# A change to a kernel

A Trainium2 kernel in raw Bass. Each change is traced through the code before it is run; then its result is given, and at the end why.

## The inputs

From the reference program:

~~~python
D_MODEL = 1024
BATCH = 1
SEQ = 128
DEPTH = 2
DEC_BATCH = 1
DEC_SEQ = 512
PAST_LEN = 128
GRID_W = 64
ATT_HEADS = 8
ATT_QK_DIM = 64
ATT_V_DIM = 2 * ATT_QK_DIM
ATT_QK_WIDTH = ATT_HEADS * 2 * ATT_QK_DIM
ATT_WIDTH = ATT_HEADS * ATT_V_DIM
ROPE_BASE = 10000.0
ROPE_AXIS_DIM = ATT_QK_DIM // 2
Q_BLOCK = 128
CONV_WIDTH = D_MODEL
CONV_K = 3
REC_HEADS = 8
REC_DK = 128
REC_DV = D_MODEL // REC_HEADS
REC_KW = REC_HEADS * REC_DK
REC_WIDTH = REC_HEADS * REC_DV
REC_CHUNK = 32
N_BRANCH = 3
PEER_HEADS = 8
PEER_N_KEYS = 128
PEER_N_EXPERTS = PEER_N_KEYS * PEER_N_KEYS
PEER_KEY_DIM = 256
PEER_HALF = PEER_KEY_DIM // 2
PEER_TOPK = 16
PEER_BLOCK = 128
LN_EPS = 1e-5
DEEPNORM_ALPHA = (2 * DEPTH) ** 0.25
DEEPNORM_BETA = (8 * DEPTH) ** -0.25
IN_SIZES = (ATT_QK_WIDTH, ATT_QK_WIDTH, ATT_WIDTH,
            CONV_WIDTH, CONV_WIDTH, CONV_WIDTH,
            REC_KW, REC_KW, REC_KW, REC_WIDTH, REC_WIDTH,
            N_BRANCH * D_MODEL)
W_IN_COLS = sum(IN_SIZES)
~~~

The reference program's inputs, by name, type and shape:

~~~text
x_prompt: float32 [1, 128, 1024]
x_sample: float32 [1, 512, 1024]
c: float32 [1, 1024]
cache_attn_k: float32 [1, 2, 128, 8, 128]
cache_attn_v: float32 [1, 2, 128, 8, 128]
state_hgrn: float32 [1, 2, 2, 8, 128, 128]
c_ctx: float32 [1024]
mod_w: float32 [2, 1024, 6144]
mod_b: float32 [2, 6144]
w_in: float32 [2, 1024, 14336]
attn_lambda: float32 [2, 4, 64]
attn_subln: float32 [2, 128]
conv_w: float32 [2, 3, 1024]
conv_b: float32 [2, 1024]
rec_lb: float32 [2, 2, 1024]
rec_norm: float32 [2, 128]
w_branch: float32 [2, 3, 1024, 1024]
w_out: float32 [2, 1024, 1024]
ln_g: float32 [2, 2, 1024]
ln_b: float32 [2, 2, 1024]
peer_wq: float32 [2, 1024, 2048]
peer_keys: float32 [2, 8, 2, 128, 128]
peer_u: float32 [2, 16384, 1024]
peer_v: float32 [2, 16384, 1024]
~~~

## The kernel

This version passes the check below. Parts that the changes do not touch are left out, as marked.

~~~python
import math
from contextlib import ExitStack, contextmanager
import numpy as np
import concourse.bass as bass
from concourse import mybir
F32 = mybir.dt.float32
F32R = mybir.dt.float32r
U32 = mybir.dt.uint32
ALU = mybir.AluOpType
ACT = mybir.ActivationFunctionType
AX = mybir.AxisListType
P = 128
# ... lines 13 to 17 left out
TOK = LAT + CTX
NB = TOK // P
CHUNK = 512
HALF = CHUNK // 2
HEADS = 8
# ... lines 23 to 31 left out
TINY = 2.0 ** -63
# ... lines 33 to 35 left out
ZQ, ZK, ZV, ZB, ZC, ZX, RQ, RFF, RFB, RI, RG, ZG = 0, 2, 4, 6, 8, 10, 12, 14, 16, 18, 20, 22
# ... lines 37 to 46 left out
def stage(nc, *names):
    with ExitStack() as ctx:
        sems = [ctx.enter_context(nc.semaphore(n)) for n in names]
# ... lines 50 to 52 left out
        with nc.Block(no_gpsimd_drain=True) as block:
            yield block, sems
# ... lines 55 to 57 left out
    def __init__(self, weights, act_split, channel_major, engine, evac, after_on=None, after=None, after_all=False):
        self.weights, self.act_split, self.channel_major = weights, act_split, channel_major
        self.engine, self.evac, self.after_on, self.after, self.after_all = engine, evac, after_on, after, after_all
# ... lines 61 to 83 left out
def projections(nc, name, jobs, ring, beside=None):
# ... lines 85 to 95 left out
    with ExitStack() as ctx:
# ... lines 97 to 99 left out
        with stage(nc, f"{name}_w0", f"{name}_w1", f"{name}_tile", f"{name}_free0", f"{name}_free1",
                   f"{name}_free2", f"{name}_free3", f"{name}_dve", f"{name}_act", f"{name}_high", f"{name}_low",
                   f"{name}_pool", f"{name}_turned",
                   *[f"{name}_first{i}" for i in range(PIECES)], *[f"{name}_{n}" for n in beside.names]) as (block, sems):
            w_loaded, tile_done, slot_free = sems[0:2], sems[2], sems[3:7]
            dve_steps, act_steps, high_done, low_done, pool_steps, turn_high = sems[7:13]
            first_loaded, beside.S = sems[13:13 + PIECES], sems[13 + PIECES:]
# ... lines 107 to 121 left out
            def _(sp):
                first = weighted[0].weights
                for p, (k0, k1) in enumerate(pieces(0)):
                    sp.dma_start(ring[0][:, k0:k1, 0:HALF], first[:, k0:k1, 0:HALF]).then_inc(first_loaded[p], 16)
                sp.dma_start(ring[0][:, :, HALF:], first[:, :, HALF:]).then_inc(w_loaded[0], 16)
                beside.load(sp)
                for c, job in enumerate(weighted[1:], 1):
                    if c >= 2:
                        sp.wait_ge(low_done, splits(2 * (c - 2) + 1))
                    sp.dma_start(ring[c % 2][:], job.weights).then_inc(w_loaded[c % 2], 16)
                beside.finish(sp)
            @block.tensor
            def _(pe):
                for t, (r, m) in enumerate(tiles):
# ... lines 136 to 146 left out
                    if m == 0 and i > 0:
                        pe.wait_ge(low_done, splits(i))
# ... lines 149 to 158 left out
                    for at, toks in spans:
                        for k in range(KT):
                            if t == 0 and at == 0:
                                for p, (k0, k1) in enumerate(pieces(0)):
                                    if k == k0:
                                        pe.wait_ge(low_done, p + 1)
                            for n, (w, x) in enumerate(((wh, xh), (wh, xl), (wl, xh))):
                                w_ap, x_ap = w[:, k, w_cols], x[:, k, toks]
                                lhs, rhs = (w_ap, x_ap) if job.channel_major else (x_ap, w_ap)
                                cols = TOK // 2 if job.channel_major else HALF
# ... lines 169 to 183 left out
            def _(act):
                def split(i):
                    for p, (k0, k1) in enumerate(pieces(i)):
# ... lines 187 to 190 left out
                        act.activation(w_high[i % 2][:, k0:k1, :], raw(i)[:, k0:k1, :], ACT.Copy).then_inc(high_done, 1)
# ... lines 192 to 210 left out
            def _(dve):
                def split(i):
                    for p, (k0, k1) in enumerate(pieces(i)):
                        dve.wait_ge(high_done, splits(i) if i else p + 1)
                        low_part(nc, w_low[i % 2][:, k0:k1, :], raw(i)[:, k0:k1, :], w_high[i % 2][:, k0:k1, :]).then_inc(low_done, 1)
# ... lines 216 to 238 left out
            def _(pool):
                beside.prepare(pool)
                step = Steps(pool, pool_steps)
                for t, (r, m) in enumerate(tiles):
                    job, e = runs[r]
                    if isinstance(job, Job) and job.after_on == "gpsimd":
                        pool.wait_ge(slot_free[t % 4], t // 4 + 1)
                        job.after(step, m, e)
MOD_CHUNKS = 6 * D // CHUNK
MOD_GROUPS = 4
class Modulation:
# ... lines 250 to 259 left out
    def load_small(self, sp, T, l, zeroed, small_in):
        sp.wait_ge(zeroed, 2)
# ... lines 262 to 273 left out
    def clear(self, pool, zeroed):
        self.nc.gpsimd.memset(self.rows[:], 0.0).then_inc(zeroed, 1)
        self.nc.gpsimd.memset(self.csilu[:], 0.0).then_inc(zeroed, 1)
    def add_bias(self, summed):
        for j in range(3):
            bank = self.rows[:, 4 * j:4 * j + 4, :].rearrange("p a n -> p (a n)")
            self.nc.vector.tensor_tensor(bank, self.psum[:, 512 * j:512 * (j + 1)], bank, ALU.add).then_inc(summed, 1)
# ... lines 281 to 287 left out
def modulation(nc, l, T, ring):
    with ExitStack() as ctx:
# ... lines 290 to 292 left out
        with stage(nc, *[f"mod_w{i}" for i in range(n)], "mod_zero", "mod_in", "mod_silu", "mod_tile", "mod_sum", "mod_out") as (block, sems):
            w_loaded, (zeroed, small_in, silu_done, tile_done, summed, rows_out) = sems[0:n], sems[n:]
            @block.sync
            def _(sp):
                for i in range(2):
                    sp.dma_start(bufs[i][:], mod_weights(T, l, i)).then_inc(w_loaded[i], 16)
                mod.load_small(sp, T, l, zeroed, small_in)
                for i in range(2, MOD_CHUNKS):
                    if i >= n:
                        sp.wait_ge(tile_done, i - n + 1)
                    sp.dma_start(bufs[i % n][:], mod_weights(T, l, i)).then_inc(w_loaded[i % n], 16)
                mod.store(sp, T, l, summed, rows_out)
            @block.gpsimd
            def _(pool):
                mod.clear(pool, zeroed)
            @block.scalar
            def _(act):
                mod.silu(act, small_in, silu_done)
            @block.tensor
            def _(pe):
                pe.wait_ge(silu_done, 1)
                for i in range(MOD_CHUNKS):
                    pe.wait_ge(w_loaded[i % n], 16 * (i // n + 1))
                    mod.multiply(i, bufs[i % n]).then_inc(tile_done, 1)
            @block.vector
            def _(dve):
                dve.wait_ge(tile_done, MOD_CHUNKS)
                mod.add_bias(summed)
def mod_row(T, l, cond, part):
    return T["mod_rows"][bass.ds(l, 1), cond, part * D:(part + 1) * D].to_broadcast([P, D])
def modulate_and_transpose(nc, l, T, x_src, h_split, ident, first_part):
    high, low = h_split
    with ExitStack() as ctx:
# ... lines 326 to 328 left out
        with stage(nc, "mt_x", "mt_vec_in", "mt_dve", "mt_tp", "mt_high", "mt_low") as (
                block, (x_in, vec_in, dve_steps, transposed, high_done, low_done)):
            @block.sync
            def _(sp):
                for cond in range(2):
                    for j in range(2):
                        sp.dma_start(vec[:, cond, j, :], mod_row(T, l, cond, first_part + j)).then_inc(vec_in, 16)
                for b in range(NB):
                    sp.dma_start(xb[b][:], x_src(b)).then_inc(x_in, 16)
            @block.vector
            def _(dve):
                step = Steps(dve, dve_steps)
                dve.wait_ge(vec_in, 64)
                dve.wait_ge(x_in, 16 * NB)
                step(nc.vector.tensor_scalar(vec[:, :, 1, :], vec[:, :, 1, :], 1.0, None, ALU.add))
                for b in range(NB + 1):
                    if b < NB:
                        cond = b // (NB - 1)
                        step(nc.vector.tensor_tensor(xb[b][:], xb[b][:], vec[:, cond, 1, :], ALU.mult))
                        step(nc.vector.tensor_tensor(xb[b][:], xb[b][:], vec[:, cond, 0, :], ALU.add))
                    if b > 0:
                        dve.wait_ge(high_done, b)
                        cols = slice((b - 1) * P, b * P)
                        low_part(nc, low[:, :, cols], psum[(b - 1) % 2][:].rearrange("p (k t) -> p k t", k=KT), high[:, :, cols]).then_inc(low_done, 1)
            @block.tensor
            def _(pe):
                for b in range(NB):
                    pe.wait_ge(dve_steps, 3 + 2 * b)
                    if b >= 2:
                        pe.wait_ge(low_done, b - 1)
                    for k in range(KT):
                        last = nc.tensor.transpose(psum[b % 2][:, k * P:(k + 1) * P], xb[b][:, k * P:(k + 1) * P], ident[:])
                    last.then_inc(transposed, 1)
            @block.scalar
            def _(act):
                for b in range(NB):
                    act.wait_ge(transposed, b + 1)
                    act.activation(high[:, :, b * P:(b + 1) * P],
                                   psum[b % 2][:].rearrange("p (k t) -> p k t", k=KT), ACT.Copy).then_inc(high_done, 1)
def merge_jobs(nc, l, T, branch, h_split, branch_split, sig, merged_t, merged_split=None):
# ... lines 369 to 385 left out
    gates = [Job(w_in(T, l, ZG + 2 * branch + c), h_split, True, "scalar", gate(c)) for c in range(2)]
# ... lines 387 to 405 left out
def conv_branch(nc, l, T, h_split, u, y, merged_t, ring):
    with ExitStack() as ctx:
        cw = ctx.enter_context(nc.sbuf_tensor("conv_w_sb", [P, KT, 4], F32))
        out_split = [ctx.enter_context(nc.sbuf_tensor(f"conv_out_{part}", [P, KT, TOK], F32R)) for part in ("high", "low")]
# ... lines 410 to 442 left out
        gates, products = merge_jobs(nc, l, T, 1, h_split, out_split, u[:, :, 0:TOK], merged_t)
# ... lines 444 to 446 left out
def attention(nc, l, T, h_split, o_tok, v_tok, ring, ident):
    with ExitStack() as ctx:
        def sb(name, shape):
            return ctx.enter_context(nc.sbuf_tensor(name, shape, F32))
# ... lines 451 to 464 left out
def attention_core(nc, l, T, q_t, k_t, v_tok, o_tok, ring, ident):
    BLOCKS, KEYS = NB, LAT + CTX
    UNITS = HEADS * BLOCKS
    with ExitStack() as ctx:
        def sb(name, shape):
            return ctx.enter_context(nc.sbuf_tensor(name, shape, F32))
# ... lines 471 to 486 left out
        ps_o = ctx.enter_context(nc.psum_tensor("att_ps_o", [P, 512], F32))
        def where(n):
            return n // BLOCKS, n % BLOCKS
# ... lines 490 to 494 left out
        with stage(nc, "ac_in", "ac_lam", "ac_lexp", "ac_rot", "ac_rotused", "ac_rope", "ac_staged", "ac_score", "ac_bias",
                   "ac_exp", "ac_mixed", "ac_tp", "ac_ptc", "ac_pv", "ac_out", "ac_dve", "ac_knt", "ac_kout") as (block, sems):
            (loaded, lam_sum, lam_exp, rot_done, rot_used, rope_steps, staged, scored, biased, exped, mixed, transposed,
             pt_ready, pv_done, o_out, dve_steps, kn_done, k_out) = sems
            @block.sync
            def _(sp):
                one = bass.ds(l, 1)
                for dst, src in ((rot[:], T["rot"]), (cos, T["cos"]), (sin, T["sin"]),
                                 (kc, T["kc"][one].rearrange("a p h j -> (a p) h j")), (v_old, T["vc"][one].rearrange("a p n -> (a p) n")), (lam0[:], T["lam0"]),
                                 (lam_in[:], T["lam"][one].rearrange("a x d -> a (x d)").to_broadcast([P, 4 * QK]).rearrange("p (x d) -> p x d", x=4))):
                    sp.dma_start(dst, src).then_inc(loaded, 16)
                sp.dma_start(T["new_v"][one].rearrange("a p n -> (a p) n"), v_tok[:, NB - 1, :]).then_inc(k_out, 16)
                sp.wait_ge(kn_done, HEADS)
                sp.dma_start(T["new_k"][one].rearrange("a p n -> (a p) n"), k_new).then_inc(k_out, 16)
                sp.wait_ge(k_out, 32)
# ... lines 510 to 564 left out
            def _(pool):
                pool.wait_ge(loaded, 16 * 7)
                step = Steps(pool, rope_steps)
                for h in range(HEADS):
                    j = h % 2
                    if h >= 2:
                        pool.wait_ge(pv_done, BLOCKS * (h - 1))
                    for x, (src, dst) in enumerate(((q_t, qs[j]), (k_t, ks[j]))):
                        step(nc.gpsimd.tensor_tensor(dst[:, 0:LAT], src[:, h, 0:LAT], cos, ALU.mult))
                        pool.wait_ge(rot_used, 2 * h + x + 1)
                        step(nc.gpsimd.tensor_tensor(dst[:, 0:LAT], dst[:, 0:LAT], rotated[x][:], ALU.add))
                    step(nc.gpsimd.tensor_copy(qs[j][:, LAT:TOK], q_t[:, h, LAT:TOK]))
                    step(nc.gpsimd.tensor_copy(ks[j][:, KEYS:KEYS + CTX], k_t[:, h, LAT:TOK]))
                    nc.gpsimd.tensor_copy(ks[j][:, LAT:KEYS], kc[:, h, :]).then_inc(staged, 1)
            @block.scalar
            def _(act):
                def exps(n):
                    w = width(n)
                    for m in range(2):
                        act.wait_ge(biased, 2 * n + m + 1)
                        act.activation(prob[n % 2][:, m, 0:w], ps_s[:, m, 0:w], ACT.Exp, bias=bias[:, n % 2, m:m + 1], scale=-1.0,
                                       accum_out=rs[:, n % 2, m:m + 1]).then_inc(exped, 1)
                def take(n):
                    w = width(n)
                    act.wait_ge(transposed, n + 1)
                    if n >= 2:
                        act.wait_ge(pv_done, n - 1)
                    act.activation(prob_t[n % 2][:, 0:w], ps_t[:, 0:w], ACT.Copy).then_inc(pt_ready, 1)
                act.wait_ge(lam_sum, 1)
                act.activation(lam[:, 2:4], lam[:, 0:2], ACT.Exp).then_inc(lam_exp, 1)
                exps(0)
                for n in range(UNITS):
                    if n + 1 < UNITS:
                        exps(n + 1)
                    take(n)
            @block.vector
            def _(dve):
# ... lines 602 to 610 left out
                def mix(n):
# ... lines 612 to 617 left out
                    V.scalar_tensor_tensor(pr[:, 0, 0:w], pr[:, 1, 0:w], ratio[:, n % 2:n % 2 + 1], pr[:, 0, 0:w], ALU.mult, ALU.add).then_inc(mixed, 1)
                def store(n):
                    h, u = where(n)
                    dve.wait_ge(pv_done, n + 1)
                    if u == 0:
                        V.tensor_copy(k_new[:, h * P:(h + 1) * P], ps_o[:, P:2 * P]).then_inc(kn_done, 1)
                    V.tensor_scalar(o_tok[:, u, h * P:(h + 1) * P], ps_o[:, 0:P], ri[:, n % 2, 0:1], None, ALU.mult).then_inc(o_out, 1)
# ... lines 625 to 628 left out
                V.tensor_reduce(lam[:, 0:2], lam_pr[:], AX.X, ALU.add).then_inc(lam_sum, 1)
# ... lines 630 to 643 left out
class NormBeside(Beside):
    names = ("column", "ms", "root", "ready")
    def __init__(self, nc, ctx, name, o_tok, scratch, weight, factor):
        def sb(n, shape):
            return ctx.enter_context(nc.sbuf_tensor(f"{name}_{n}", shape, F32))
        self.nc, self.o_tok, self.scratch, self.weight, self.factor = nc, o_tok, scratch, weight, factor
# ... lines 650 to 658 left out
    def vector_first(self, dve, step):
        V, ms_done, root_done = self.nc.vector, self.S[1], self.S[2]
# ... lines 661 to 663 left out
        V.tensor_scalar(self.ms[:], self.ms[:], 1.0 / P, EPS, ALU.mult, ALU.add).then_inc(ms_done, 1)
# ... lines 665 to 691 left out
def recurrent_branch(nc, l, T, h_split, q_t, o_tok, kk, ring, ident):
    with ExitStack() as ctx:
# ... lines 694 to 702 left out
        for d, first in enumerate((RFF, RFB)):
# ... lines 704 to 722 left out
            scan(nc, l, T, d, q_t, i_tok, kk, o_tok, ring, ident)
def recurrent_out(nc, l, T, h_split, o_tok, sig, merged_t, ring, ident):
    with ExitStack() as ctx:
        branch_split = [ctx.enter_context(nc.sbuf_tensor(f"rec_out_{part}", [P, KT, TOK], F32R)) for part in ("high", "low")]
        gate = merged_t[:].rearrange("p k t -> p (k t)").rearrange("p (b n) -> p b n", b=NB)
        beside = NormBeside(nc, ctx, "recm", o_tok, sig.rearrange("p k t -> p (k t)")[:, 0:D],
# ... lines 729 to 733 left out
        def times_gate(c):
            def after(step, m, half):
                for j in range(2):
                    h = 4 * c + 2 * half + j
                    at = slice(h * P, (h + 1) * P)
                    last = nc.vector.scalar_tensor_tensor(o_tok[:, m, at], o_tok[:, m, at], beside.rstd[:, m * HEADS + h:m * HEADS + h + 1],
# ... lines 740 to 744 left out
        gates, products = merge_jobs(nc, l, T, 2, h_split, branch_split, sig, merged_t)
        turn = Turn(o_tok, branch_split, beside.column[:, 0:1], ident)
        projections(nc, "recm", jobs + [gates[0], turn, gates[1]] + products, ring, beside)
class MixerEnd(AttentionBeside):
# ... lines 749 to 753 left out
    def finish(self, sp):
# ... lines 755 to 761 left out
        for i in range(2):
            sp.wait_ge(self.low_done, self.split_of(self.output + i))
            sp.dma_start(self.ring[i][:], self.mod_rows(i)).then_inc(done, 16)
        sp.wait_ge(done, 16 * (NB + 2))
def attention_out(nc, l, T, h_split, o_tok, sig, merged_t, y_tok, x_tok, rows, ring, ident):
    with ExitStack() as ctx:
        branch_split = [ctx.enter_context(nc.sbuf_tensor(f"att_out_{part}", [P, KT, TOK], F32R)) for part in ("high", "low")]
        scratch = sig[:, KT // 2:, :].rearrange("p k t -> p (k t)")[:, 0:D]
        beside = MixerEnd(nc, ctx, "attm", o_tok, scratch, T["subln"][bass.ds(l, 1), :].rearrange("a p -> p a"),
                          T["lam_keep"][bass.ds(l, 1)].rearrange("a p n -> (a p) n"))
        gates, products = merge_jobs(nc, l, T, 0, h_split, branch_split, sig, merged_t, h_split)
        turn = Turn(o_tok, branch_split, beside.column[:, 0:1], ident)
        gate = o_tok[:, 0:2, :]
        def evac(c):
            def f(eng, ps, m, step, half):
                cols = half_cols(c, half)
                if c == 0 and half == 0 and m == 0:
                    eng.wait_ge(beside.S[4], 32)
                return nc.vector.tensor_tensor(y_tok[:, m, cols], ps[:, 0:HALF], gate[:, m // (NB - 1), cols], ALU.mult)
# ... lines 781 to 785 left out
        projections(nc, "attm", [gates[0], turn, gates[1]] + products + out, ring, beside)
def prepare(nc, T, ident):
    with ExitStack() as ctx:
        def sb(name, shape):
            return ctx.enter_context(nc.sbuf_tensor(name, shape, F32))
        lb_in, rows = sb("lb_in", [2, DEPTH, D]), sb("lb_out", [2, DEPTH, 2, D])
        top, total, sel = sb("lb_top", [2, 1, D]), sb("lb_total", [2, D]), sb("lb_sel", [2, DEPTH])
        with stage(nc, "pre_in", "pre_lb", "pre_exp", "pre_dve", "pre_rows", "pre_out") as (
                block, (copied, lb_loaded, exped, dve_steps, rows_done, lb_out)):
            @block.sync
            def _(sp):
                sp.dma_start(lb_in[:], T["rec_lb"].rearrange("j d n -> d j n")).then_inc(lb_loaded, 16)
                sp.dma_start(sel[:], T["sel"][0:2, :]).then_inc(lb_loaded, 16)
                for dst, src in ((T["x_rows"][0:LAT, :], T["x_sample"]), (T["x_rows"][LAT:TOK, :], T["x_prompt"]), (ident[:], T["ident"])):
                    sp.dma_start(dst, src).then_inc(copied, 16)
                sp.wait_ge(rows_done, 1)
                sp.dma_start(T["lb_rows"].rearrange("d l a n -> d (l a n)"), rows[:].rearrange("p l a n -> p (l a n)")).then_inc(lb_out, 16)
                sp.wait_ge(lb_out, 16)
                sp.wait_ge(copied, 48)
            @block.scalar
            def _(act):
                act.wait_ge(dve_steps, 2)
                act.activation(lb_in[:], lb_in[:], ACT.Exp).then_inc(exped, 1)
            @block.vector
            def _(dve):
                step = Steps(dve, dve_steps)
                dve.wait_ge(lb_loaded, 32)
                step(nc.vector.tensor_tensor(top[:, 0, :], lb_in[:, 0, :], lb_in[:, 1, :], ALU.max))
                step(nc.vector.tensor_tensor(lb_in[:], lb_in[:], top[:].to_broadcast([2, DEPTH, D]), ALU.subtract))
                dve.wait_ge(exped, 1)
                step(nc.vector.tensor_tensor(total[:], lb_in[:, 0, :], lb_in[:, 1, :], ALU.add))
                step(nc.vector.reciprocal(total[:], total[:]))
                step(nc.vector.tensor_tensor(total[:], lb_in[:, 1, :], total[:], ALU.mult))
                for j in range(DEPTH):
                    step(nc.vector.tensor_scalar(rows[:, j, 0, :], total[:], sel[:, j:j + 1], None, ALU.mult))
                    last = nc.vector.tensor_scalar(rows[:, j, 1, :], rows[:, j, 0, :], -1.0, 1.0, ALU.mult, ALU.add)
                last.then_inc(rows_done, 1)
def scan(nc, l, T, d, q_t, i_tok, kk, o_tok, ring, ident):
    blocks = list(range(NB)) if d == 0 else list(range(NB - 1, -1, -1))
    G = HEADS // 2
    W = G * P
    UNITS, GROUPS = NB * HEADS, NB * HEADS // G
# ... lines 828 to 833 left out
    with ExitStack() as ctx:
        def sb(name, shape, dt=F32):
            return ctx.enter_context(nc.sbuf_tensor(f"scan{d}_{name}", shape, dt))
# ... lines 837 to 841 left out
        lf = sb("lf", [P, W])
# ... lines 843 to 849 left out
        ps_o = [ctx.enter_context(nc.psum_tensor(f"scan{d}_ps_o{j}", [P, 512], F32)) for j in range(2)]
        def cols(t, h, n=1):
            return t[:, h * P:(h + n) * P]
        def where(n):
            return blocks[n // HEADS], n % HEADS
        def group(t, g):
            return t[:, blocks[g // 2], (g % 2) * W:(g % 2 + 1) * W]
        def span_item(n):
            return 1 + n + min((n + G - 1) // G, GROUPS - 1)
# ... lines 859 to 867 stand in the diff
                sp.dma_start(xs[0][:], T["levels"][d].rearrange("p a t -> p (a t)")).then_inc(loaded, 16)
                sp.dma_start(cols(xs[1], 0), T["suffix"][d]).then_inc(loaded, 16)
                sp.dma_start(cmask[:], T["cmask"][d]).then_inc(loaded, 16)
                sp.dma_start(bmask[:], T["bmask"]).then_inc(loaded, 16)
                sp.dma_start(state[:], T["state"][one, d].rearrange("a p n -> (a p) n")).then_inc(loaded, 16)
                sp.wait_ge(s_done, (blocks.index(CTX_BLOCK) + 1) * HEADS)
                sp.dma_start(T["new_state"][one, d].rearrange("a p n -> (a p) n"), state_ctx[:]).then_inc(s_out, 16)
                sp.wait_ge(s_out, 16)
            @block.tensor
            def _(pe):
                def turn(g):
# ... lines 879 to 884 stand in the diff
                        nc.tensor.matmul(ps[:, 0:W], suffix[:], lfp[g % 2][:], start=m == 0, stop=m == 1)
                    for h in range(G):
                        last = nc.tensor.transpose(ps[:, 512 + h * P:512 + (h + 1) * P], cols(group(kk, g), h), ident[:])
                    last.then_inc(spans, 1)
                def span_sums(n):
                    x, g = span_item(n), n // G
                    if x >= 2:
                        pe.wait_ge(exped, x - 1)
                    for c in (0, 512):
                        for m, lfp in enumerate((lf_high, lf_low)):
                            last = nc.tensor.matmul(ps_d[x % 2][:, c:c + 512], cols(lfp[g % 2], n % G), levels[:, c:c + 512], start=m == 0, stop=m == 1)
                    last.then_inc(spans, 1)
                def ahead(n):
                    if n < UNITS:
                        span_sums(n)
                        if n % G == 0 and n // G + 1 < GROUPS:
                            turn(n // G + 1)
                def pairs(n):
                    b, h = where(n)
                    g, hg = n // G, n % G
                    x, a_ps = xs[n % 4], ps_a[n % 2]
                    pe.wait_ge(x_done, n + 1)
                    if n >= 2:
                        pe.wait_ge(w_done, n - 1)
# ... lines 909 to 918 left out
                        piece(CW + t * SUB, SUB, x, 5 * P + s * SUB, x, 5 * P + t * SUB, s)
                    for s in (2 * lower, 2 * lower + 1):
                        last = piece(CW + 2 * upper * SUB, 2 * SUB, x, 6 * P + s * SUB, x, 6 * P + 2 * upper * SUB, s)
                    last.then_inc(a_done, 1)
                def outputs(n):
                    b, h = where(n)
                    g, hg = n // G, n % G
                    o, s = cols(ps_o[n % 2], 0), cols(ps_o[n % 2], 1)
                    pe.wait_ge(w_done, n + 1)
# ... lines 928 to 933 stand in the diff
                    if latent:
                        if n >= HEADS:
                            pe.wait_ge(s_done, n - HEADS + 1)
                        nc.tensor.matmul(o, cols(xs[n % 4], LEVELS), cols(state, h), start=False, stop=True)
                    nc.tensor.matmul(s, cols(k_dec[g % 3], hg), values, start=True, stop=True).then_inc(o_done, 1)
                pe.wait_ge(loaded, 16 * 5)
                pe.wait_ge(zeroed, 2)
                pe.wait_ge(cast, 2)
                turn(0)
                ahead(0)
                ahead(1)
                for n in range(UNITS):
                    pairs(n)
                    ahead(n + 2)
# ... lines 948 to 955 stand in the diff
                    act.wait_ge(ln_done, g + 1)
                    if g >= 2:
                        act.wait_ge(spans, span_item(G * (g - 1) - 1) + 1)
                    act.activation(lf_high[g % 2][:], lf[:], ACT.Copy).then_inc(high_done, 1)
                def rests(g):
                    x = turn_item(g)
                    act.wait_ge(spans, x + 1)
                    if g >= 3:
                        act.wait_ge(o_done, G * (g - 2))
                    act.activation(k_dec[g % 3][:], ps_d[x % 2][:, 0:W], ACT.Exp).then_inc(turned, 1)
                    act.activation(k_tr[g % 3][:], ps_d[x % 2][:, 512:], ACT.Copy).then_inc(exped, 1)
                def side(g, first, last):
                    view = sides[g % 2].rearrange("p (h a t) -> p h a t", h=G, a=XW)
                    keys = k_tr[g % 3][:].rearrange("p (h t) -> p h t", h=G)
                    queries = q_t[:, (g % 2) * G:(g % 2 + 1) * G, blocks[g // 2] * P:(blocks[g // 2] + 1) * P]
                    if first == 0:
                        act.wait_ge(exped, turn_item(g) + 1)
                        if g >= 2:
                            act.wait_ge(x_done, G * (g - 1))
                    for i in range(first, last):
# ... lines 976 to 982 left out
                        copied = act.activation(out, src, ACT.Copy)
                    if last == 2 * LEVELS + 1:
                        copied.then_inc(sides_done, 1)
                def exps(n):
                    x = span_item(n)
                    act.wait_ge(spans, x + 1)
                    if n >= 4:
                        act.wait_ge(o_done, n - 3)
                    act.activation(xs[n % 4][:], ps_d[x % 2][:], ACT.Exp).then_inc(exped, 1)
                nc.scalar.preload_act_table_set("natural_log_exp_and_others")
                act.wait_ge(loaded, 16 * 5)
                act.activation(levels[:], xs[0][:], ACT.Copy).then_inc(cast, 1)
                act.activation(suffix[:], cols(xs[1], 0), ACT.Copy).then_inc(cast, 1)
                act.wait_ge(cast, 2)
                logs(0)
                logs(1)
                rests(0)
# ... lines 1000 to 1005 stand in the diff
                            rests(g + 1)
                            side(g + 1, 0, 2)
                        elif n % G == 1:
                            side(g + 1, 2, 7)
                        elif n % G == 2:
                            side(g + 1, 7, 11)
                            if g + 2 < GROUPS:
# ... lines 1013 to 1032 stand in the diff
                    x = xs[n % 4]
                    dve.wait_ge(exped, span_item(n) + 1)
                    dve.wait_ge(sides_done, g + 1)
                    step(V.tensor_copy(decay[:, n % 8:n % 8 + 1], x[:, LEVELS * P + edge:LEVELS * P + edge + 1]))
                    V.tensor_tensor(x[:], x[:], sides[g % 2][:, hg * XW * P:(hg + 1) * XW * P], ALU.mult).then_inc(x_done, 1)
                def assemble(n):
                    a_ps = ps_a[n % 2]
                    dve.wait_ge(a_done, n + 1)
                    step(V.tensor_tensor(part[:], a_ps[:, 0:CW], cmask[:], ALU.mult))
                    step(V.tensor_reduce(summed[:], part[:].rearrange("p (a c) -> p c a", a=COMPS), AX.X, ALU.add))
                    step(V.tensor_tensor(spread[:].rearrange("p (s c) -> p s c", c=SUB), summed[:].unsqueeze(1).to_broadcast([P, P // SUB, SUB]),
                                         bmask[:], ALU.mult))
                    if n >= 2:
                        dve.wait_ge(o_done, n - 1)
                    V.tensor_tensor(weights[n % 2][:], spread[:], a_ps[:, CW:CW + P], ALU.add).then_inc(w_done, 1)
                def carry(n):
                    b, h = where(n)
# ... lines 1050 to 1058 stand in the diff
                    else:
# ... lines 1060 to 1070 stand in the diff
                times(1)
                for n in range(UNITS):
                    if n + 2 < UNITS:
                        times(n + 2)
                    if n % G == 0 and n // G + 1 < GROUPS:
                        decayed(n // G + 1)
# ... lines 1077 to 1084 stand in the diff
def residual_norm(nc, l, T, name, which, y_tok, x_tok, x_from, h_tok, gate_part, x_to):
    with ExitStack() as ctx:
        def sb(n, shape):
            return ctx.enter_context(nc.sbuf_tensor(f"{name}_{n}", shape, F32))
        gb = sb("gb", [P, 2, D])
        vec = sb("vec", [P, 2, 2, D]) if h_tok is not None else None
        scale = sb("ysc", [P, 2, D]) if gate_part is not None else None
        stats, mv, root, nbias = sb("stats", [P, NB, 12]), sb("mv", [P, NB, 2]), sb("root", [P, NB]), sb("nb", [P, NB])
        with stage(nc, f"{name}_in", f"{name}_dve", f"{name}_var", f"{name}_root", f"{name}_xd", f"{name}_out") as (
                block, (loaded, dve_steps, var_done, root_done, x_done, stored)):
            n_in = 2 + (NB if x_from is not None else 0) + (4 if h_tok is not None else 0) + (2 if gate_part is not None else 0)
            @block.sync
            def _(sp):
                one = bass.ds(l, 1)
                sp.dma_start(gb[:, 0, :], T["ln_g"][one, which, :].to_broadcast([P, D])).then_inc(loaded, 16)
                sp.dma_start(gb[:, 1, :], T["ln_b"][one, which, :].to_broadcast([P, D])).then_inc(loaded, 16)
                if x_from is not None:
                    for b in range(NB):
                        sp.dma_start(x_tok[:, b, :], x_from(b)).then_inc(loaded, 16)
                if h_tok is not None:
                    for cond in range(2):
                        for j in range(2):
                            sp.dma_start(vec[:, cond, j, :], mod_row(T, l, cond, 3 + j)).then_inc(loaded, 16)
                if scale is not None:
                    for cond in range(2):
                        sp.dma_start(scale[:, cond, :], mod_row(T, l, cond, gate_part)).then_inc(loaded, 16)
                if x_to is not None:
                    for b in range(NB):
                        sp.wait_ge(x_done, b + 1)
                        sp.dma_start(x_to(b), x_tok[:, b, :]).then_inc(stored, 16)
                    sp.wait_ge(stored, 16 * NB)
            @block.scalar
            def _(act):
                act.wait_ge(var_done, 1)
                act.activation(root[:], mv[:, :, 1], ACT.Sqrt).then_inc(root_done, 1)
            @block.vector
            def _(dve):
                step = Steps(dve, dve_steps)
                dve.wait_ge(loaded, 16 * n_in)
                if vec is not None:
                    step(nc.vector.tensor_scalar(vec[:, :, 1, :], vec[:, :, 1, :], 1.0, None, ALU.add))
                for b in range(NB):
                    if scale is not None:
                        step(nc.vector.tensor_tensor(y_tok[:, b, :], y_tok[:, b, :], scale[:, b // (NB - 1), :], ALU.mult))
                    step(nc.vector.scalar_tensor_tensor(x_tok[:, b, :], x_tok[:, b, :], ALPHA, y_tok[:, b, :], ALU.mult, ALU.add))
# ... lines 1130 to 1132 left out
                nc.vector.tensor_scalar(mv[:, :, 1], mv[:, :, 1], EPS, None, ALU.add).then_inc(var_done, 1)
                dve.wait_ge(root_done, 1)
                step(nc.vector.reciprocal(root[:], root[:]))
                for b in range(NB):
# ... lines 1137 to 1139 left out
                    nc.vector.tensor_tensor(x, x, gb[:, 1, :], ALU.add).then_inc(x_done, 1)
                    if h_tok is not None:
                        cond = b // (NB - 1)
                        dve.wait_ge(x_done, b + 1)
                        step(nc.vector.tensor_tensor(h_tok[:, b, :], x, vec[:, cond, 1, :], ALU.mult))
                        step(nc.vector.tensor_tensor(h_tok[:, b, :], h_tok[:, b, :], vec[:, cond, 0, :], ALU.add))
def first_norm(nc, l, T, y_tok, x_tok, gb, early, h_tok, h_split, x_to, ring, ident):
    high, low = h_split
    after = bass.ds(l + 1, 1)
    with ExitStack() as ctx:
        def sb(n, shape):
            return ctx.enter_context(nc.sbuf_tensor(f"ln1_{n}", shape, F32))
# ... lines 1152 to 1156 left out
        with stage(nc, "ln1_w0", "ln1_w1", "ln1_w2", "ln1_w3", "ln1_vec", "ln1_dve", "ln1_var", "ln1_rt", "ln1_xd", "ln1_hd", "ln1_out",
                   "ln1_tp", "ln1_high", "ln1_low", "ln1_zero", "ln1_small", "ln1_silu", "ln1_tile", "ln1_sum", "ln1_rows") as (block, sems):
            w_loaded = sems[0:4]
            vec_in, dve_steps, var_done, root_done, x_done, h_done, stored, transposed, high_done, low_done = sems[4:14]
            zeroed, small_in, silu_done, tile_done, summed, rows_out = sems[14:]
            @block.sync
            def _(sp):
                for cond in range(2):
                    for j in range(2):
                        sp.dma_start(vec[:, cond, j, :], mod_row(T, l, cond, 3 + j)).then_inc(vec_in, 16)
                for j, row in enumerate(("ln_g", "ln_b")):
                    sp.dma_start(gb[:, j, :], T[row][bass.ds(l, 1), 0, :].to_broadcast([P, D])).then_inc(vec_in, 16)
                mod.load_small(sp, T, after, zeroed, small_in)
                for i in range(2, MOD_CHUNKS):
                    if i >= 4:
                        sp.wait_ge(tile_done, i - 3)
                    sp.dma_start(bufs[i % 4][:], mod_weights(T, after, i)).then_inc(w_loaded[i % 4], 16)
                mod.store(sp, T, after, summed, rows_out)
            @block.gpsimd
            def _(pool):
                mod.clear(pool, zeroed)
            @block.tensor
            def _(pe):
# ... lines 1180 to 1183 left out
                def turn(b):
                    pe.wait_ge(h_done, b + 1)
                    if b >= 2:
                        pe.wait_ge(low_done, b - 1)
# ... lines 1188 to 1199 left out
            def _(act):
                mod.silu(act, small_in, silu_done)
                act.wait_ge(var_done, 1)
                act.activation(root[:], mv[:, :, 1], ACT.Sqrt).then_inc(root_done, 1)
                for b in range(NB):
                    act.wait_ge(x_done, b + 1)
                    act.dma_start(x_to(b), x_tok[:, b, :]).then_inc(stored, 16)
                    act.wait_ge(transposed, b + 1)
                    act.activation(high[:, :, b * P:(b + 1) * P], psum[b % 2][:].rearrange("p (k t) -> p k t", k=KT),
                                   ACT.Copy).then_inc(high_done, 1)
                act.wait_ge(stored, 16 * NB)
            @block.vector
            def _(dve):
                step = Steps(dve, dve_steps)
                V = nc.vector
                def low_of(b):
                    cols = slice(b * P, (b + 1) * P)
                    dve.wait_ge(high_done, b + 1)
                    low_part(nc, low[:, :, cols], psum[b % 2][:].rearrange("p (k t) -> p k t", k=KT), high[:, :, cols]).then_inc(low_done, 1)
# ... lines 1219 to 1224 left out
                V.tensor_scalar(mv[:, :, 1], mv[:, :, 1], EPS, None, ALU.add).then_inc(var_done, 1)
# ... lines 1226 to 1229 left out
                for b in range(NB):
                    x, h, cond = x_tok[:, b, :], h_tok[:, b, :], b // (NB - 1)
                    step(V.scalar_tensor_tensor(x, x, mv[:, b, 0:1], gb[:, 0, :], ALU.subtract, ALU.mult))
                    V.scalar_tensor_tensor(x, x, root[:, b:b + 1], gb[:, 1, :], ALU.mult, ALU.add).then_inc(x_done, 1)
                    dve.wait_ge(x_done, b + 1)
                    step(V.tensor_tensor(h, x, vec[:, cond, 1, :], ALU.mult))
                    V.tensor_tensor(h, h, vec[:, cond, 0, :], ALU.add).then_inc(h_done, 1)
# ... lines 1237 to 1241 left out
def experts(nc, l, T, h_split, h_tok, y_tok, early, small, ident, u_in, v_in, ring):
    units = NB * PH
    with ExitStack() as ctx:
        def sb(name, shape, dt=F32):
            return ctx.enter_context(nc.sbuf_tensor(name, shape, dt))
# ... lines 1247 to 1278 left out
        def where(n):
            return n // NB, n % NB
# ... lines 1281 to 1283 left out
        with stage(nc, "ex_in", "ex_wraw", "ex_high", "ex_low", "ex_asked", "ex_turned", "ex_scored", "ex_udone", "ex_vdone", "ex_gelu",
                   "ex_wgt", "ex_diagd", "ex_yout", "ex_going", "ex_dve", "ex_routed", "ex_recip", "ex_picking", "ex_listed", "ex_rows") as (block, sems):
            (loaded, raw_in, high_done, low_done, asked, turned, scored, u_used, v_used, gelu_done,
             w_ready, diag_ready, y_out, going, dve_steps, routed, recip_done, picking, listed, rows_ready) = sems
            @block.sync
            def _(sp):
                def weights(h):
                    if h:
                        sp.wait_ge(low_done, h)
                    sp.dma_start(raw, T["peer_wq"][bass.ds(l, 1), h // 2].rearrange("a p k n -> (a p) k n")[
                        :, :, (h % 2) * HALF:(h % 2 + 1) * HALF]).then_inc(raw_in, 16)
                weights(0)
                sp.dma_start(keys, T["peer_keys"][bass.ds(l, 1)].rearrange("a p s n -> (a p) s n")).then_inc(loaded, 16)
                sp.dma_start(iota[:], T["iota"]).then_inc(loaded, 16)
                sp.dma_start(base[:], T["base"]).then_inc(loaded, 16)
                for h in range(1, PH):
                    weights(h)
# ... lines 1301 to 1323 left out
            def _(dve):
                V = nc.vector
                def choose(n):
# ... lines 1327 to 1363 left out
                    V.tensor_scalar(index[n % 4][:], num[:, 0], base[:, bass.ds(l, 1)], None, ALU.add).then_inc(routed, 1)
                    assert step.n == CHOICE_STEPS, step.n
                def low(h):
                    dve.wait_ge(high_done, h + 1)
                    low_part(nc, w_low[h % 2][:], raw, w_high[h % 2][:]).then_inc(low_done, 1)
                def gather_sum(n):
# ... lines 1370 to 1373 left out
                    else:
                        V.tensor_tensor(y_tok[:, b, :], y_tok[:, b, :], ps_y[n % 2][:], ALU.add).then_inc(y_out, 1)
# ... lines 1376 to 1380 left out
                for n in range(units):
                    h, b = where(n)
                    dve.wait_ge(rows_ready, n + 1)
                    for s in range(TOPK):
                        row = u_row[s % U_SLOTS]
                        dve.wait_ge(u_in[s % U_SLOTS], (l * units + n) * 32 + 16 * (s // U_SLOTS + 1))
                        V.tensor_tensor_reduce(out=row, in0=row, in1=ps_h[:], scale=1.0, scalar=0.0, op0=ALU.mult,
                                               op1=ALU.add, accum_out=dot[n % 2][:, s:s + 1]).then_inc(u_used, 1)
# ... lines 1389 to 1400 left out
            def _(act):
                def high(h):
# ... lines 1403 to 1405 left out
                    act.activation(w_high[h % 2][:], raw, ACT.Copy).then_inc(high_done, 1)
                def turn(n):
# ... lines 1408 to 1413 left out
                    act.activation(q_t[job % 2][:, :, 0:width], ps_q[:, :, 0:width], ACT.Copy).then_inc(turned, 1)
                def rows_of(n):
                    act.activation(ps_h[:], h_tok[:, where(n)[1], :], ACT.Copy).then_inc(rows_ready, 1)
# ... lines 1417 to 1421 left out
                for n in range(units):
# ... lines 1423 to 1430 left out
                    for s in range(TOPK):
                        if TOPK * n + s >= DIAGS:
                            act.wait_ge(v_used, TOPK * n + s + 1 - DIAGS)
                        act.activation(diag[s % DIAGS], ident[:], ACT.Copy, scale=wgt[n % 2][:, s:s + 1]).then_inc(diag_ready, 1)
# ... lines 1435 to 1441 left out
            def _(pe):
                def ask(n):
# ... lines 1444 to 1446 left out
                    pe.wait_ge(low_done, h + 1)
# ... lines 1448 to 1493 left out
        def _(sp):
            for dst, src in pairs:
                sp.dma_start(dst, src).then_inc(done, 16)
            sp.wait_ge(done, 16 * len(pairs))
def trunk(nc, T, depth=DEPTH, stop=None):
    with ExitStack() as ctx:
        def sb(name, shape, dt=F32):
            return ctx.enter_context(nc.sbuf_tensor(name, shape, dt))
# ... lines 1502 to 1615 left out
~~~

## The check

Each version is built for the chip and then run in the instruction-level simulator with its race detector on. The run must end, and the outputs must be finite and agree with the reference within bounds. A version can fail by a data race, a semaphore race, a deadlock, NaN or inf, wrong values, a read of memory that it has not written, or a refusal by the build. The simulator fills memory that was never written with NaN and refuses most reads of bytes that still belong to an earlier tile.

## Change 1, to the kernel above

~~~diff
--- before.py
+++ after.py
@@ -859,9 +859,10 @@
         def turn_item(g):
             return span_item(G * (g - 1)) + 1 if g else 0
         with stage(nc, "sc_in", "sc_cast", "sc_gate", "sc_ln", "sc_high", "sc_low", "sc_span", "sc_exped", "sc_turned", "sc_kdec",
-                   "sc_side", "sc_x", "sc_zero", "sc_a", "sc_w", "sc_o", "sc_state", "sc_dve", "sc_out") as (block, sems):
+                   "sc_side", "sc_x", "sc_zero", "sc_a", "sc_w", "sc_o", "sc_state", "sc_dve", "sc_out",
+                   "sc_rest", "sc_taken") as (block, sems):
             (loaded, cast, gate_ready, ln_done, high_done, low_done, spans, exped, turned, kdec_done,
-             sides_done, x_done, zeroed, a_done, w_done, o_done, s_done, dve_steps, s_out) = sems
+             sides_done, x_done, zeroed, a_done, w_done, o_done, s_done, dve_steps, s_out, rest_ready, o_taken) = sems
             @block.sync
             def _(sp):
                 one = bass.ds(l, 1)
@@ -879,6 +880,7 @@
                     x = turn_item(g)
                     ps = ps_d[x % 2]
                     pe.wait_ge(low_done, g + 1)
+                    pe.wait_ge(rest_ready, g + 1)
                     if x >= 2:
                         pe.wait_ge(exped, x - 1)
                     for m, lfp in enumerate((lf_high, lf_low)):
@@ -928,6 +930,8 @@
                     pe.wait_ge(kdec_done, g + 1)
                     if n >= 2:
                         pe.wait_ge(s_done, n - 1)
+                        if d == 0:
+                            pe.wait_ge(o_taken, n - 1)
                     values = cols(i_tok[:, b, :], h)
                     latent = b != CTX_BLOCK
                     nc.tensor.matmul(o, weights[n % 2][:], values, start=True, stop=not latent)
@@ -948,8 +952,20 @@
                     if n:
                         outputs(n - 1)
                 outputs(UNITS - 1)
+            @block.gpsimd
+            def _(pool):
+                for g in range(GROUPS):
+                    if g:
+                        pool.wait_ge(low_done, g)
+                    nc.gpsimd.tensor_scalar(lf[:], group(kk, g), TINY, None, ALU.max).then_inc(gate_ready, 1)
+                    pool.wait_ge(gate_ready, g + 1)
+                    nc.gpsimd.tensor_scalar(group(kk, g), group(kk, g), -1.0, 1.0, ALU.mult, ALU.add).then_inc(rest_ready, 1)
             @block.scalar
             def _(act):
+                def take(n):
+                    b, h = where(n)
+                    act.wait_ge(o_done, n + 1)
+                    act.activation(cols(o_tok[:, b, :], h), cols(ps_o[n % 2], 0), ACT.Copy).then_inc(o_taken, 1)
                 def logs(g):
                     act.wait_ge(gate_ready, g + 1)
                     act.activation(lf[:], lf[:], ACT.Ln).then_inc(ln_done, 1)
@@ -1000,6 +1016,8 @@
                 side(0, 0, 2 * LEVELS + 1)
                 for n in range(UNITS):
                     g = n // G
+                    if d == 0 and n >= 4:
+                        take(n - 4)
                     exps(n)
                     if g + 1 < GROUPS:
                         if n % G == 0:
@@ -1013,20 +1031,19 @@
                                 logs(g + 2)
                         else:
                             side(g + 1, 11, 15)
+                if d == 0:
+                    for n in range(UNITS - 4, UNITS):
+                        take(n)
             @block.vector
             def _(dve):
                 step = Steps(dve, dve_steps)
                 V = nc.vector
-                def gates(g):
-                    if g:
-                        dve.wait_ge(low_done, g)
-                    V.tensor_scalar(lf[:], group(kk, g), TINY, None, ALU.max).then_inc(gate_ready, 1)
-                    step(V.tensor_scalar(group(kk, g), group(kk, g), -1.0, 1.0, ALU.mult, ALU.add))
                 def low(g):
                     dve.wait_ge(high_done, g + 1)
                     low_part(nc, lf_low[g % 2][:], lf[:], lf_high[g % 2][:]).then_inc(low_done, 1)
                 def decayed(g):
                     dve.wait_ge(turned, g + 1)
+                    dve.wait_ge(rest_ready, g + 1)
                     V.tensor_tensor(k_dec[g % 3][:], k_dec[g % 3][:], group(kk, g), ALU.mult).then_inc(kdec_done, 1)
                 def times(n):
                     g, hg = n // G, n % G
@@ -1050,9 +1067,7 @@
                     s = cols(ps_o[n % 2], 1)
                     dve.wait_ge(o_done, n + 1)
                     o = cols(o_tok[:, b, :], h)
-                    if d == 0:
-                        V.tensor_copy(o, cols(ps_o[n % 2], 0))
-                    else:
+                    if d == 1:
                         V.tensor_tensor(o, o, cols(ps_o[n % 2], 0), ALU.add)
                     if b == CTX_BLOCK:
                         V.tensor_copy(cols(state_ctx, h), s).then_inc(s_done, 1)
@@ -1060,11 +1075,8 @@
                         V.scalar_tensor_tensor(cols(state, h), cols(state, h), decay[:, n % 8:n % 8 + 1], s, ALU.mult, ALU.add).then_inc(s_done, 1)
                 for j in range(2):
                     V.memset(ps_a[j][:, CW:CW + P], 0.0).then_inc(zeroed, 1)
-                gates(0)
                 low(0)
-                gates(1)
                 low(1)
-                gates(2)
                 decayed(0)
                 dve.wait_ge(loaded, 16 * 5)
                 times(0)
@@ -1077,8 +1089,6 @@
                     if n % G == 1 and n // G + 2 < GROUPS:
                         low(n // G + 2)
                     assemble(n)
-                    if n % G == G - 1 and (n + 1) // G + 2 < GROUPS:
-                        gates((n + 1) // G + 2)
                     if n:
                         carry(n - 1)
                 carry(UNITS - 1)
~~~

### Trace

1. The diff, in order.
- Stage: adds semaphores `rest_ready` and `o_taken`.
- `turn(g)` on PE: adds a wait on `rest_ready`.
- `outputs(n)` on PE: adds a wait on `o_taken` when `d == 0`, n >= 2.
- New Pool block: writes `lf` and rewrites `group(kk, g)`, incrementing `gate_ready` and `rest_ready`.
- ACT: new `take(n)`, PSUM `ps_o[n % 2]` columns 0:128 to `o_tok`, called as `take(n - 4)` before `exps(n)`, with four calls at the end.
- DVE: loses `gates` and the `d == 0` copy; `decayed` gains a `rest_ready` wait.

2. Semaphores. The tuple has 19 names before and 21 after, and the stage list gains two in the same order. `rest_ready` is incremented only by Pool and `o_taken` only by ACT. Neither crosses another incrementer.

3. Pool legality. `lf[:]` is SBUF [128, 512] and `group(kk, g)` is an SBUF slice of 512 columns. No PSUM operand reaches Pool. The max and the mult/add are ordinary `tensor_scalar` forms. Legal by the Trainium skill's GPSIMD page, which denies only PSUM here.

4. Can Pool overwrite `lf` while it is in use? For g=0 no wait is needed. For g=1 Pool waits `low_done` 1. `low(0)` waits `high_done` 1, which ACT posts after `Ln` (waited by `ln_done`) and after the Copy. So Ln, Copy and `low_part` of group 0 are all finished. For g=2 it waits 2, and the last group waits GROUPS-1. Closed by `pool.wait_ge(low_done, g)`.

5. `kk` on Pool. The second instruction overwrites what the first reads; `pool.wait_ge(gate_ready, g + 1)` stands between them. PE transposes `group(kk, g)` after `rest_ready` g+1; `decayed(g)` waits the same count. The old ordering through DVE is thus replaced. The last value, GROUPS, is waited by PE and DVE, so `no_gpsimd_drain=True` leaves no Pool access behind.

6. Start-up cycle? ACT runs `logs(0)`, `logs(1)`, `rests(0)`. `logs(1)` needs `gate_ready` 2, which needs `low_done` 1, from DVE `low(0)`, needing `high_done` 1 from `logs(0)`. DVE then does `low(1)` and waits `turned` 1 in `decayed(0)`. PE `turn(0)` needs `low_done` 1 and `rest_ready` 1. Pool g=2 needs `low_done` 2, which `low(1)` gives. Nothing waits backwards.

7. Steady cycle through `take`? PE runs `outputs(m)` in trip m+1 and needs `o_taken` m-1, meaning `take(m-2)`, issued in ACT trip m+2. That take needs `o_done` m-1, from `outputs(m-2)`. Before it, ACT must finish `exps(m+1)`, whose `span_sums(m+1)` PE issued in trip m-1. For m=10: `outputs(10)` in PE trip 11 needs `take(8)`, ACT trip 12; `exps(11)` needs PE trip 9. That holds. DVE trip n needs `exps(n+2)`, hence `take(n-2)`, hence `outputs(n-2)` in PE trip n-1, which needs `assemble(n-2)` and `carry(n-4)`, both earlier on DVE.

8. `logs(g+2)` in ACT trip 4g+2 waits for the span of unit 4g+3, PE trip 4g+1. PE first runs `outputs(4g-1)`, needing `take(4g-3)`, from ACT trip 4g+1, already issued. `span_item(4g+3)` is 5g+5, so PE wants `exped` 5g+4, covering items through 5g+3, unit 4g+1. Done. The tail takes UNITS-4 to UNITS-1 supply the last `outputs`, which needs UNITS-2. No deadlock.

9. Overwrite of `ps_o`. `outputs(n)` waits `s_done` n-1 (carry n-2) and `o_taken` n-1 (take n-2). Both readers of that bank are finished before PE writes. For `d == 1` DVE reads `o` before posting `s_done` for the same unit, as before. `o_tok` in `d == 0` is written only by ACT; the `d == 1` additions run in a later stage.

10. Two readers of one bank. `ps_o` is `[P, 512]` F32, 2048 bytes per partition, exactly one bank each. `o` is columns 0:128 and `s` columns 128:256 of that same bank, on all four quadrants. ACT `take(n)` waits `act.wait_ge(o_done, n + 1)`; DVE `carry(n)` waits `dve.wait_ge(o_done, n + 1)`. Does anything order these two? The Trainium skill's PSUM page says ACT and DVE on one bank and quadrant at once raise `PSUM_COLLISION`, read against read included and at disjoint columns too.

11. Search for an order, n=6. `take(6)` is in ACT trip 10, after `exps(9)` and the side work of trip 9. `exps(9)` needs `span_sums(9)`, PE trip 7, issued before `outputs(6)` in that same trip. Of the other engines' counts, the side copies wait only for older `x_done` ones: for n=6, `side(3, ...)` asks `x_done` 8, whose `times(7)` is DVE trip 5. `carry(6)` is in DVE trip 7, after `times(9)` and `assemble(7)`. None of ACT's waits asks for `s_done` 7. In the other direction DVE reaches `carry(6)` without asking for `o_taken`; `times(9)` needs only ACT trip 9. So the reads are unordered.

12. Do they merely look unordered? When both engines idle on `o_done` 7, one PE completion releases both at once. The tail does the same: `take(UNITS-1)` and `carry(UNITS-1)` both wait `o_done` UNITS with no other work left on either side. Before the change DVE alone read `ps_o`, so this pair is new.

13. In the printed sharing of PSUM between ACT and DVE by `high` then `low_part`, `high_done` stands between the readers. This pair has no counterpart.

14. Weighing. The lifetimes of `lf`, `kk` and `ps_o`, and the wait graph, close. What stays open is `take(n)` on ACT against `carry(n)` on DVE in one `ps_o` bank, with only `o_done` before both. That is forecast to be reported as a bank conflict. The doubt is whether the detector reports two reads; if not, the version should pass.

Verdict before the run: it fails with a data race (chance of passing: 42 in 100).

### Result

The version failed with a data race.

~~~text
PsumBankConflict: PSUM bank conflict (core 0): DVE READ(scan0_ps_o0) and the earlier Activation READ(scan0_ps_o0) both use PSUM bank 6, partitions 0-31, and nothing orders them: the earlier instruction is Activation instruction #95 and engine DVE is only synchronized with Activation instructions through #90.
Prior Instruction I-4426 : ACT Activation wait:S[sc_o]>=1 out=[dt.float32@room0_set:[[5152, 128], [1, 128]]] in=[dt.float32@scan0_ps_o0_set:[[512, 128], [1, 128]], 0, 1, 0] func=ActivationFunctionType.Copy  update:S[sc_taken]++1
Current Instruction I-4869 : DVE TensorScalarPtr wait:S[sc_o]>=1 out=[dt.float32@scan0_state_set:[[1024, 128], [1, 128]]] in=[dt.float32@scan0_state_set:[[1024, 128], [1, 128]], dt.float32@scan0_decay_set:[[8, 128], [1, 1]], dt.float32@scan0_ps_o0_set+128:[[512, 128], [1, 128]]] op0=AluOpType.mult reverse0=False op1=AluOpType.add reverse1=False apply_transpose=False is_tensor_scalar_addr=False is_scalar_tensor_tensor=True is_tensor_tensor_scan=False negate_second_output=False  update:S[sc_state]++1
~~~

## Trying a fix

Steps 10 to 12 found this: the DVE read of `scan0_ps_o0` in `carry(n)` and the earlier Activation read in `take(n)`, bank 6, partitions 0-31, share only `sc_o`. DVE knows ACT through #90, not #95. `take(n)` must wait for `s_done` n+1; it runs trips later.

~~~diff
--- before.py
+++ after.py
@@ -966,4 +966,5 @@
                     b, h = where(n)
                     act.wait_ge(o_done, n + 1)
+                    act.wait_ge(s_done, n + 1)
                     act.activation(cols(o_tok[:, b, :], h), cols(ps_o[n % 2], 0), ACT.Copy).then_inc(o_taken, 1)
                 def logs(g):
~~~

`s_done` n+1 is posted by the read in `carry(n)`, so `take(n)` follows it; the next read of that bank follows `outputs(n + 2)`, which waits for `o_taken` n+1. The risk is a cycle. `carry(n)` stands in DVE trip n+1 and needs at most `exps(n + 3)`, issued before `take(n)` in ACT trip n+4; the tail also closes. A fault hidden behind the bank conflict is the remaining, smaller doubt. Chance of passing: 86 in 100.

The patched version passed the check.

The run confirms that ordering `carry(n)` before `take(n)` removes the bank conflict and closes no cycle in the simulator; the patched version was not run on a chip. The patch cures the fault and keeps both Pool gates and ACT copies. It gives up overlap of the two reads. `carry(n)` waiting for `o_taken` n+1 when `d == 0` is another place to mend; that form was not run.

## Why change 1 failed

The Trainium skill's PSUM page gives the rule: two engines on one bank and quadrant collide, reads included, and disjoint columns do not separate them. If the reads overlap, a chip raises `PSUM_COLLISION` and mostly returns wrong data. Before the change, DVE alone made both reads of `ps_o`, since `carry` did the copy as well.

The trace in hindsight. The forecast was right, and by the real cause. Step 10 decided it by putting `o` and `s` in one bank, and step 11 showed that no wait orders the readers. Its example of unit 6 holds on recount, and the message names a pair of the same kind at unit 0.

Step 8's `span_item(4g+3)` = 5g+5 and step 7's trips also recount correctly. Step 14's doubt, whether the detector reports two reads, is settled: it does. The move of the gates to Pool stays in the patched version, which agrees with steps 3 to 6 as far as the simulator shows.

To carry over. When a PSUM copy moves to another engine, list every read and write by the other engines in the same bank and quadrant, and see that a wait orders each against the moved copy. A shared wait on the producer does not order two readers, even at disjoint columns.
